# A change to a kernel

A Trainium2 kernel in raw Bass. Each change is traced through the code before it is run; then its result is given, and at the end why.

## The inputs

From the reference program:

~~~python
D_MODEL = 1024
BATCH = 1
SEQ = 1024
DEPTH = 2
N_META = 16
HEAD_DIM = 64
N_Q_HEADS = 16
N_KV_HEADS = 4
Q_PER_KV = N_Q_HEADS // N_KV_HEADS
D_ATTN = N_Q_HEADS * HEAD_DIM
D_KV = N_KV_HEADS * HEAD_DIM
WINDOW = 128
BLOCK = 128
ROPE_THETA = 10000.0
ATTN_SCALE = HEAD_DIM ** -0.5
NEG_INF = -1e30
D_SSM = D_MODEL // 2
SSM_GROUP = 16
N_SSM_GROUPS = D_SSM // SSM_GROUP
SSM_STATE = 64
DT_MIN = 1e-3
DT_MAX = 1e-1
D_FF = 4 * D_MODEL
RMS_EPS = 1e-6
D_IN = D_SSM + D_ATTN + 2 * D_KV + 2 * D_MODEL
kernel_name = "hybrid_s5_swa_sink_gated_block"
_drawn_inputs = setup_inputs
def setup_inputs(seed: int = 0) -> dict:
    key = jax.random.key(seed)
    ks = jax.random.split(key, 24)
    f32 = jnp.float32
    def nrm(k, shape, std):
        return std * jax.random.normal(k, shape, f32)
    G, N, C = N_SSM_GROUPS, SSM_STATE, SSM_GROUP
    a_im_init = math.pi * jnp.arange(N, dtype=f32)[None, None, :]
    return {
        "x": nrm(ks[0], (BATCH, SEQ, D_MODEL), 1.0),
        "meta_tokens": nrm(ks[1], (N_META, D_MODEL), 1.0),
        "norm_mix_pre": 1.0 + nrm(ks[2], (DEPTH, D_MODEL), 0.02),
        "norm_mix_post": 1.0 + nrm(ks[3], (DEPTH, D_MODEL), 0.02),
        "norm_mlp_pre": 1.0 + nrm(ks[4], (DEPTH, D_MODEL), 0.02),
        "norm_mlp_post": 1.0 + nrm(ks[5], (DEPTH, D_MODEL), 0.02),
        "w_in": nrm(ks[6], (DEPTH, D_MODEL, D_IN), D_MODEL ** -0.5),
        "ssm_a_re": -0.5 + nrm(ks[7], (DEPTH, G, N), 0.01),
        "ssm_a_im": a_im_init + nrm(ks[8], (DEPTH, G, N), 0.01),
        "ssm_log_dt": jax.random.uniform(ks[9], (DEPTH, G), f32, math.log(DT_MIN), math.log(DT_MAX)),
        "ssm_b_re": nrm(ks[10], (DEPTH, G, N, C), (2.0 * C) ** -0.5),
        "ssm_b_im": nrm(ks[11], (DEPTH, G, N, C), (2.0 * C) ** -0.5),
        "ssm_c_re": nrm(ks[12], (DEPTH, G, C, N), 0.5),
        "ssm_c_im": nrm(ks[13], (DEPTH, G, C, N), 0.5),
        "ssm_d": nrm(ks[14], (DEPTH, G, C), 1.0),
        "w_glu": nrm(ks[15], (DEPTH, D_SSM, D_SSM), D_SSM ** -0.5),
        "b_glu": nrm(ks[16], (DEPTH, D_SSM), 0.01),
        "attn_sinks": nrm(ks[17], (DEPTH, N_Q_HEADS), 0.5),
        "w_o_ssm": nrm(ks[18], (DEPTH, D_SSM, D_MODEL), D_SSM ** -0.5),
        "w_o_attn": nrm(ks[19], (DEPTH, D_ATTN, D_MODEL), D_ATTN ** -0.5),
        "w_out": nrm(ks[20], (DEPTH, D_MODEL, D_MODEL), D_MODEL ** -0.5),
        "w_up": nrm(ks[21], (DEPTH, D_MODEL, D_FF), D_MODEL ** -0.5),
        "w_down": nrm(ks[22], (DEPTH, D_FF, D_MODEL), D_FF ** -0.5),
    }
def setup_inputs(seed=0):
    import zlib
    import numpy as np
    out = dict(_drawn_inputs(seed))
    spreads = {}
    factors = {'norm_mix_post': 3.07,
     'norm_mlp_pre': 8.975,
     'norm_mlp_post': 9.74,
     'ssm_a_re': 64.0,
     'b_glu': 8.0,
     'attn_sinks': 8.0}
    for name, (base, spread) in spreads.items():
        noise = np.random.default_rng([zlib.crc32(name.encode()), seed]).standard_normal(out[name].shape)
        drawn = base * np.exp(spread * noise) if base else spread * noise
        out[name] = __import__('jax').numpy.asarray(drawn.astype(out[name].dtype))
    for name, factor in factors.items():
        out[name] = (out[name] * factor).astype(out[name].dtype)
    return out
~~~

## The kernel

This version passes the check below. Parts that the changes do not touch are left out, as marked.

~~~python
from contextlib import ExitStack
import numpy as np
import concourse.bass as bass
from concourse import mybir
P = 128
D = 1024
SEQ = 1024
NMETA = 16
DEPTH = 2
KD = D // P
L = SEQ + NMETA
NC3 = 3
CW = 348
LP = NC3 * CW
NBLK = SEQ // P
# ... lines 16 to 30 left out
KEYS = 288
KOFF = 144
NEG = -1e30
# ... lines 34 to 40 stand in the diff
ALU = mybir.AluOpType
ACT = mybir.ActivationFunctionType
AX = mybir.AxisListType
ds = bass.ds
def a_use(s):
# ... lines 46 to 55 stand in the diff
    if s < 60:
# ... lines 57 to 63 stand in the diff
        base = (nc.sbuf_base + 31) // 32 * 32
        def at(name, shape, off, dt=F32):
            return nc.alloc_sbuf_tensor_at(name, shape, dt, offset=base + 4 * off, align_bytes=4)
        TL = KD * LP
        HH, HL = at("h_hi", [P, KD, LP], 0, F32R), at("h_lo", [P, KD, LP], TL, F32R)
        XO = at("x_old", [P, KD, LP], TL)
        BH, BL = at("b_hi", [P, KD, LP], 2 * TL, F32R), at("b_lo", [P, KD, LP], 3 * TL, F32R)
        X, XR = at("x_res", [P, KD, LP], 4 * TL), at("z2_split", [P, KD, LP], 4 * TL, F32R)
        WRAW = at("w_raw", [P, 2, KD, P], 5 * TL)
        WHI, WLO = at("w_hi", [P, 2, KD, P], 5 * TL + 2048, F32R), at("w_lo", [P, 2, KD, P], 5 * TL + 4096, F32R)
        M0 = 5 * TL + 6144
        ident = at("ident", [P, P], M0)
# ... lines 76 to 79 left out
        mask0 = at("mask0", [P, NMETA], M0 + 360)
        bgluh = at("bgluh", [P, DEPTH, 4], M0 + 376)
        stat = at("att_stat", [P, 6, NH], M0 + 384)
        M1 = M0 + 480
        MT = at("m_tiles", [P, 4, LP], M1)
        s_sb = at("s_sb", [P, 4, KEYS], M1)
        mask_cur = at("mask_cur", [P, KEYS], M1 + 1152)
        mask_rest = at("mask_rest", [P, KEYS], M1 + 1440)
        pt_sb = at("pt_sb", [P, 2, 4, P], M1 + 1728)
        PW = at("pw", [P, CT + 1, NP, 2], M1 + 2752)
        PWs = at("pw_s", [P, CT + 1, NP, 2], M1 + 3040)
        P8 = at("p8", [P, RUN + 1, NP, 2], M1 + 3328)
        P8s = at("p8_s", [P, RUN + 1, NP, 2], M1 + 3776)
        FB = at("f_b", [P, NP, 2], M1 + 4224)
        FBs = at("f_bs", [P, NP, 2], M1 + 4256)
        BB = at("b_bar", [P, 4, 2, CG], M1 + 4288)
        T1p = at("pool_t1", [P, P], M1 + 4416)
        T2p = at("pool_t2", [P, P], M1 + 4544)
        pm_sb = at("pm_sb", [P, 4, 32], M1 + 4672)
        assert M0 + 480 + 4800 <= (nc.sbuf_usable_end - base) // 4 - 8, (M1 + 4672, nc.sbuf_usable_end - base)
        QY = at("qy", [P, KD, LP], 2 * TL)
        R1 = 3 * TL
        cosb, sinb = at("cosb", [P, LP], R1), at("sinb", [P, LP], R1 + LP)
        rot = at("rot", [P, LP], R1 + 2 * LP)
        rt1, rt2 = at("rt1", [P, LP], R1 + 3 * LP), at("rt2", [P, LP], R1 + 4 * LP)
        ut = at("u_tok", [P, LP], R1 + 5 * LP)
        ust = at("u_stage", [P, 2, CT, NCH], R1 + 6 * LP)
        Uch = at("u_chunk", [P, 8, NCH], R1)
        St = at("s5_state", [P, 4, 2, NCH + 1], R1 + 1040)
        MinT = at("m_in_t", [P, 4, 2, CT * CG], R1 + 2088)
        Min = at("m_in", [P, 4, 2, P], R1 + 3112)
        Mtoe = at("m_toe", [P, 8, P], R1 + 4136)
        W9 = at("w9", [P, 4, 2, (CT + 1) * CG], R1 + 5160)
        dsk = at("d_skip", [P, 8], R1 + 6312)
        Gs = at("g_small", [P, 8, P], R1 + 2088)
        nv, ny, nt, rstd = (at(f"n_{k}", [P, LP], 2 * TL + i * LP) for i, k in enumerate(("v", "y", "t", "rstd")))
        sqr = at("sq_ring", [P, 2, LP], 2 * TL + 4 * LP)
        nx = at("n_x", [P, 2, LP], 2 * TL + 6 * LP)
        R2 = 4 * TL
        kbuf = at("kbuf", [P, 2, KOFF + SEQ], R2)
        Vb = at("vb", [P, NBLK + 1, 256], R2 + 2336)
        vmeta = at("vmeta", [P, 256], R2 + 4640)
        kst = at("kst", [P, NKV, KEYS], R2 + 4896)
        qst = at("qst", [P, KD, P], R2 + 6048)
        vst = at("vst", [P, 2, 256], R2 + 7072)
        ptm_sb = at("ptm_sb", [P, 4, P], R2 + 7584)
        Bx = at("b_raw", [P, 4, 2, CG], R2 + 8096)
# ... lines 127 to 132 stand in the diff
        PB = ctx.enter_context(nc.psum_tensor("ps_b", [P, 3, 512], F32))
        PC = ctx.enter_context(nc.psum_tensor("ps_c", [P, 2, 512], F32))
        PS = [PB[:, 0, :], PB[:, 1, :]]
# ... lines 136 to 140 left out
        xd = dram("x_spill", (KD, P, LP))
        gd = dram("gate_spill", (16, P, LP))
        ud = dram("u_spill", (512, CT, NCH))
        yd = dram("y_spill", (512, CT, NCH))
        def sem(name):
            return ctx.enter_context(nc.semaphore(name))
# ... lines 147 to 149 left out
        w_hi = sem("w_hi")
        w_split = sem("w_split")
        strip_done = sem("strip_done")
        free_a = sem("free_a")
# ... lines 154 to 170 left out
        tab_loaded = sem("tab_loaded")
        u_copied = sem("u_copied")
        u_stored = [sem("u_stored0"), sem("u_stored1")]
# ... lines 174 to 180 stand in the diff
        m_ready = sem("m_ready")
        exp_done = sem("exp_done")
        p_ready = sem("p_ready")
# ... lines 184 to 188 left out
        m0_done = [sem(f"meta_{k}") for k in ("scores", "max", "exp", "p", "tr", "pt", "pv", "y")]
# ... lines 190 to 235 left out
        def v3(t):
            return t.rearrange("p (c w) -> p c w", c=NC3)
        def pset(s):
            return PA if a_use(s) is not None else PB
        @block.sync
        def _(sp):
            sp.dma_start(ident[:, :], ident_t).then_inc(const_loaded, 16)
            sp.dma_start(XT[0:NMETA, 0, :], meta).then_inc(xtok_loaded, 16)
# ... lines 244 to 250 left out
            sp.dma_start(mask0[0:NMETA, :], mask0_t).then_inc(const_loaded, 16)
            sp.wait_ge(w_split, 1)
            sp.dma_start(WRAW[:, 0, :, :], W["w_in"][0:D, 0:P].rearrange("(k p) c -> p k c", p=P)).then_inc(w_loaded[0], 16)
            with sp.Fori(0, DEPTH) as l:
                S = l * STRIPS
                def strip(s, par, rows, row0, col0, ks):
                    sp.wait_ge(w_split, s + 1)
                    sp.sem_inc(passed, 1)
# ... lines 259 to 283 left out
                for k in range(2):
                    sp.wait_ge(u_stored[k], 16 * (2 * l + 2) + 16)
                sp.sem_inc(passed, 1)
                coef_loads(l * NB)
                def attention_loads(i, last=False):
# ... lines 289 to 292 left out
                    sp.sem_inc(passed, 1)
# ... lines 294 to 298 left out
                    sp.sem_inc(passed, 1)
# ... lines 300 to 315 left out
                def x_old(t, strips_done, j):
                    sp.wait_ge(strip_done, S + strips_done + 2)
                    sp.wait_ge(x_stored, 16 * ((1 + j) * KD + 16 * l))
                    sp.sem_inc(passed, 1)
# ... lines 320 to 340 left out
        def _(pe):
            pe.sem_inc(strip_done, 2)
            pe.sem_inc(sq_used, 2)
            pe.sem_inc(tr_done, 1)
            pe.wait_ge(const_loaded, 16 * 14)
            pe.wait_ge(xtok_loaded, 16 * (NBLK + 1))
            for k in range(KD):
                ps, fr = (PA, free_a) if k % 2 == 0 else (PB, free_b)
# ... lines 349 to 351 left out
                pe.transpose(ps[:, 2, 0:NMETA], XT[0:NMETA, 0, k * P:(k + 1) * P],
                             ident[0:NMETA, 0:NMETA]).then_inc(init_tr, 1)
            def pre_stats(q0):
                for k in range(KD):
                    pe.wait_ge(sq_ready, q0 + k + 1)
                    for c in range(NC3):
                        mm = pe.matmul(PA[:, c, 0:CW], ones[:, :], sqr[:, k % 2, c * CW:(c + 1) * CW],
                                       start=(k == 0), stop=(k == KD - 1))
                    mm.then_inc(sq_used, 1)
            pe.wait_ge(free_a, A_INIT + 1)
            pre_stats(0)
            with pe.Fori(0, DEPTH) as l:
                S, A, B = l * STRIPS, l * A_PER + A_INIT, l * B_PER + B_INIT
                def post_stats(a, n):
                    pe.wait_ge(free_a, A + a + 1)
                    pe.wait_ge(mix_acc, l * 16 + n + 1)
                    for c in range(NC3):
                        mm = pe.matmul(PA[:, c, 0:CW], ones[:, :], MT[:, 0, c * CW:(c + 1) * CW], start=True, stop=True)
                    mm.then_inc(stat_done, 1)
                def ksteps(ps, par, ks, rh, rl, k0, total, waits=None):
                    for k in ks:
                        if waits:
                            waits(k)
                        for t, (w, r) in enumerate(((WHI, rh), (WHI, rl), (WLO, rh))):
                            for c in range(NC3):
                                mm = pe.matmul(ps[:, c, 0:CW], w[:, par, k, :], r[:, k0 + k, c * CW:(c + 1) * CW],
                                               start=(k == 0 and t == 0), stop=(k == total - 1 and t == 2))
                    return mm
                def take(s_static, s, i2):
                    pe.wait_ge(w_split, S + s + 3)
                    if a_use(s_static) is not None:
                        pe.wait_ge(free_a, A + a_use(s_static) + i2 + 1)
                    else:
                        pe.wait_ge(free_b, B + b_use(s_static) + i2 + 1)
                def strips(s0, n, total, rh, rl, extra=0, waits=None):
                    with pe.Fori(0, n // 2) as i:
                        for par in range(2):
                            take(s0 + par, extra * 16 + s0 + 2 * i + par, i + extra * 8)
                            ksteps(pset(s0 + par), par, range(total), rh, rl, 0, total, waits).then_inc(strip_done, 1)
# ... lines 391 to 405 stand in the diff
                for h in range(NH):
# ... lines 407 to 413 stand in the diff
                for h in range(NH):
                    mm = pe.transpose(PT[0][0:NMETA, h * 16:(h + 1) * 16], pflat[0:NMETA, h * 16:(h + 1) * 16],
                                      ident[0:NMETA, 0:NMETA])
                mm.then_inc(m0_done[4], 1)
                pe.wait_ge(m0_done[5], l + 1)
                pe.sem_inc(passed, 1)
                ptm = pt_sb[:, 0, 0:2, :].rearrange("p a b -> p (a b)").rearrange("p (v j g q) -> p v g j q", v=4, j=2, g=2)
                for kv in range(NKV):
                    for g in range(2):
                        mm = pe.matmul(PO[HD * g:HD * g + HD, kv * 32:kv * 32 + 32], vmeta[0:NMETA, kv * HD:(kv + 1) * HD],
                                       ptm[0:NMETA, kv, g, :, :], start=True, stop=True)
                mm.then_inc(m0_done[6], 1)
# ... lines 426 to 435 left out
                def transposes(un, ev=None):
# ... lines 437 to 439 left out
                    for g in range(4):
                        pe.transpose(PT[0][:, g * P:(g + 1) * P], s_sb[:, g, 32:160], ident[:, :])
                        pe.transpose(PT[1][:, g * P:(g + 1) * P], s_sb[:, g, 160:288], ident[:, :])
                    pe.wait_ge(y_out, un + 1)
                    pe.transpose(PO[:, 256:384], pm_sb[:, :, :].rearrange("p a b -> p (a b)"), ident[:, :]).then_inc(tr_done, 1)
# ... lines 445 to 454 left out
                def banks_free(un):
# ... lines 456 to 458 left out
                    pe.sem_inc(passed, 1)
# ... lines 460 to 490 left out
                def s5_c(b):
                    pe.wait_ge(s5_scan, b + 1)
                    pe.wait_ge(toe_loaded, 128 * (b + 1))
                    pe.sem_inc(passed, 1)
# ... lines 495 to 502 left out
                pe.wait_ge(m0_done[7], l + 1)
                pe.sem_inc(passed, 1)
                def attention(i, first=False):
                    b = l * NB + i
                    for u8 in range(8):
                        kv = u8 % NKV
                        un = l * 32 + 8 * i + u8
                        ev = {0: (s5_ev, 3 * b + 1), 3: (s5_ev, 3 * b + 2), 4: (s5_ev, 3 * b + 3)}
                        if not first:
                            ev[1] = (s5_out_ev, b)
                        scores(un, kv, 2 * i + u8 // NKV, ev.get(u8 - 1))
# ... lines 514 to 520 stand in the diff
                        if u8 == 0:
                            s5_a0(b, un)
                        elif u8 == 1 and not first:
                            banks_free(un)
# ... lines 525 to 536 left out
                strips(S_OA, 2, KD, HH, HL, waits=lambda k: pe.wait_ge(ys_ready, l * KD + k + 1))
# ... lines 538 to 542 left out
                ksteps(PA, 0, range(KD), HH, HL, 0, KD).then_inc(strip_done, 1)
                pe.wait_ge(s5_out_ev, NB * (l + 1))
                take(S_OA + 3, S_OA + 3, 0)
                ksteps(PB, 1, range(KD), HH, HL, 0, KD).then_inc(strip_done, 1)
                strips(S_OA + 4, 4, KD, HH, HL)
                zl = BL[:, 4:8, :]
                strips(S_GLU, 4, 4, BL, zl, waits=lambda k: pe.wait_ge(z_ready, l * 4 + k + 1))
                strips(S_OS, 8, 4, XR, XR[:, 4:8, :], waits=lambda k: pe.wait_ge(z2_ready, l * 4 + k + 1))
                strips(S_OUT, 8, KD, BH, BL, waits=lambda k: pe.wait_ge(mg_ready, l * KD + k + 1))
                post_stats(A_POST1, 8)
                take(S_FF, S_FF, 0)
                pe.wait_ge(free_b, B + B_PRE2 + 1)
                for k in range(KD):
                    pe.wait_ge(h_ready, l * 16 + 8 + k + 1)
                    mm = ksteps(PA, 0, [k], HH, HL, 0, KD)
                    if k == KD - 1:
                        mm.then_inc(strip_done, 1)
                    pe.wait_ge(sq_ready, l * 16 + 8 + k + 1)
                    for c in range(NC3):
                        mm = pe.matmul(PB[:, c, 0:CW], ones[:, :], sqr[:, k % 2, c * CW:(c + 1) * CW],
                                       start=(k == 0), stop=(k == KD - 1))
                    mm.then_inc(sq_used, 1)
                def quarter(q, first=False):
                    if first:
                        take(S_FF + 1, S_FF + 1, 0)
                        ksteps(PB, 1, range(KD), HH, HL, 0, KD).then_inc(strip_done, 1)
                        strips(S_FF + 2, 6, KD, HH, HL)
                    else:
                        strips(S_FF, 8, KD, HH, HL, extra=q)
# ... lines 572 to 576 left out
                post_stats(A_POST2, 16)
                pe.wait_ge(free_a, A + A_PER + 1)
                pre_stats(l * 16 + 16)
            A, B = DEPTH * A_PER + A_INIT, DEPTH * B_PER + B_INIT
            pe.wait_ge(x_ready, 16 * DEPTH + 1)
            for n in range(NBLK):
                ps, fr, u0 = (PA, free_a, A) if n % 2 == 0 else (PB, free_b, B)
                pe.wait_ge(fr, u0 + n // 2 + 1)
                for k in range(KD):
                    mm = pe.transpose(ps[:, k // 4, (k % 4) * P:(k % 4 + 1) * P],
                                      X[:, k, NMETA + n * P:NMETA + (n + 1) * P], ident[:, :])
                mm.then_inc(out_tr, 1)
        @block.scalar
        def _(act):
# ... lines 591 to 601 stand in the diff
            act.wait_ge(pool_init, 1)
            for k in range(KD):
                ps, fr = (PA, free_a) if k % 2 == 0 else (PB, free_b)
                act.wait_ge(init_tr, k + 1)
                act.activation(X[:, k, NMETA:L].rearrange("p (c w) -> p c w", c=2), ps[:, 0:2, :], ACT.Copy)
                act.activation(X[:, k, 0:NMETA], ps[:, 2, 0:NMETA], ACT.Copy).then_inc(fr, 1)
# ... lines 608 to 612 left out
                act.activation(sqr[:, k % 2, :], X[:, k, :], ACT.Square).then_inc(sq_ready, 1)
            for k in range(KD):
                square(k, 0)
# ... lines 616 to 623 stand in the diff
                    act.wait_ge(sums, n)
                    act.activation(v3(ny[:, :]), ps[:, :, 0:CW], ACT.Ln, scale=1.0 / D, bias=EPS).then_inc(ln_done, 1)
                    act.drain()
                    act.activation(ny[:, :], ny[:, :], ACT.Exp, scale=-0.5).then_inc(rs0_done, 1)
                rsqrt0(sq_used, l * 16 + KD + 2, PA)
                for k in range(KD):
                    act.wait_ge(hx_ready, l * 8 + k + 1)
                    act.activation(HH[:, k, :], nx[:, k % 2, :], ACT.Copy).then_inc(hx_hi, 1)
                with act.Fori(0, 2) as i:
                    for par in range(2):
                        nxt(S_U + par, i)
                        act.wait_ge(strip_done, S + S_U + par + 2 * i + 3)
                        act.activation(v3(ut[:, :]), pset(par)[:, :, 0:CW], ACT.Copy).then_inc(freed(par), 1)
                        act.drain()
                        act.wait_ge(u_stored[par], 16 * (2 * l + i) + 16)
                        act.activation(ust[:, par, :, :], ut[:, 0:L].rearrange("p (j t) -> p t j", t=CT),
                                       ACT.Copy).then_inc(u_copied, 1)
                        act.wait_ge(u_copied, l * 4 + 2 * i + par + 1)
                        act.dma_start(ud[ds((2 * i + par) * P, P), :, :], ust[:, par, :, :]).then_inc(u_stored[par], 16)
# ... lines 643 to 647 left out
                with act.Fori(0, 5) as i:
                    for par in range(2):
                        nxt(S_Q + par, i)
                        act.wait_ge(strip_done, S + S_Q + par + 2 * i + 3)
                        act.wait_ge(rope_done, l * 10 + 2 * i + par + 1)
                        for qd in range(4):
# ... lines 654 to 668 stand in the diff
                        mm = act.activation(kst[HD * dh:HD * dh + HD, sh::2, 0:NMETA],
                                            kbuf[HD * sh:HD * sh + HD, :, 0:NMETA], ACT.Copy)
                mm.then_inc(stage_qk, 1)
                def stage(n):
                    act.activation(qst[:, :, :], QY[:, :, ds(NMETA + n * P, P)], ACT.Copy)
                    for sh in range(2):
                        for dh in range(2):
# ... lines 676 to 681 stand in the diff
                act.activation(stat[0:NMETA, 5, :], stat[0:NMETA, 4, :], ACT.Exp).then_inc(m0_done[2], 1)
                act.wait_ge(m0_done[4], l + 1)
                act.activation(pt_sb[0:NMETA, 0, 0:2, :], PT[0][0:NMETA, 0:256].rearrange("p (a b) -> p a b", a=2),
                               ACT.Copy).then_inc(m0_done[5], 1)
                act.wait_ge(m0_done[6], l + 1)
                def s5_outputs(i):
                    b = l * NB + i
                    act.wait_ge(s5_out, b + 1)
                    for p in (2, 3, 0, 1):
                        g0 = 4 * (p % 2) + p // 2
                        mm = act.activation(Uch[:, g0:g0 + 3:2, :], BK4[p][:, 0:2 * NCH].rearrange(
                            "p (a b) -> p a b", a=2), ACT.Copy)
# ... lines 694 to 698 left out
                def attention(i, first=False, last=False):
                    b = l * NB + i
                    for u8 in range(8):
# ... lines 702 to 708 left out
                        if kv == NKV - 1 and not (last and u8 == 7):
                            act.wait_ge(scores_done, 4 * un + 4)
                            stage(2 * i + (u8 + 1) // NKV)
                        gi = u8 // 2
                        if u8 % 2 == 0:
                            w_high((S + S_G + gi + 4 * i + 1, S2 + S_G // 2 + (gi + 1) // 2 + 2 * i), (gi + 1) % 2)
                        else:
# ... lines 716 to 722 stand in the diff
                            for ri in range(2):
                                for g2 in range(2):
                                    src = PS[0][NS * g2:NS * g2 + NS, ri * P:(ri + 1) * P].rearrange(
                                        "q (p g c) -> q p g c", p=4, g=2)[:, :, g2, :]
                                    mm = act.activation(Cc[NS * g2:NS * g2 + NS, :, ri, :], src, ACT.Copy,
# ... lines 728 to 731 left out
                        elif u8 == 3:
                            act.wait_ge(s5_pe, 3 * b + 2)
                            for hf in range(2):
                                act.activation(Gs[0:CG, hf::2, :],
                                               PT[hf][0:CG, :].rearrange("p (a b) -> p a b", a=4), ACT.Copy)
                            act.activation(Min[:, :, :, :].rearrange("q p r w -> q (p r w)").rearrange("q (c w) -> q c w", c=2),
                                           PB[:, 0:2, :], ACT.Copy).then_inc(s5_ev, 1)
                        elif u8 == 4:
                            act.wait_ge(s5_pe, 3 * b + 3)
                            for p in (2, 3, 0, 1):
                                mm = act.activation(St[:, p, :, 1:NCH + 1], BK4[p][:, 0:2 * NCH].rearrange(
                                    "p (a b) -> p a b", a=2), ACT.Copy)
                            mm.then_inc(s5_ev, 1)
                        if kv == 0:
                            act.wait_ge(pv_done, un + 1)
                            act.activation(vst[:, :, :], Vb[:, ds(2 * i + u8 // 4, 2), :], ACT.Copy)
                        act.wait_ge(tr_done, un + 2)
                        act.activation(pt_sb[:, 0, :, :], PT[0].rearrange("p (a b) -> p a b", a=4), ACT.Copy)
# ... lines 750 to 756 stand in the diff
                attention(NB - 1, last=True)
                act.wait_ge(strip_done, S + 31 + 3)
                for k in range(KD):
                    act.wait_ge(y_out, l * 32 + 30 + k // 2)
                    act.activation(HH[:, k, :], QY[:, k, :], ACT.Copy).then_inc(ys_hi, 1)
                for par in range(2):
                    nxt(S_OA + par, 0)
                s5_outputs(NB - 1)
                def gelu(i):
# ... lines 766 to 771 left out
                    act.activation(BL[:, ds(i, 1), :], X[:, ds(4 + i, 1), :], ACT.Copy, scale=0.5).then_inc(ev_hi, 1)
                with act.Fori(1, 4) as i:
                    for par in range(2):
                        nxt(S_OA + par, i)
                    gelu(i - 1)
# ... lines 777 to 783 stand in the diff
                                       ).then_inc(freed(par), 1)
                        act.wait_ge(ev_f, l * EVF + 4 + 2 * i + par + 1)
# ... lines 786 to 792 stand in the diff
                act.sem_inc(passed, 1)
                with act.Fori(0, 4) as i:
                    for par in range(2):
                        nxt(S_OUT + par, i)
                        act.wait_ge(strip_done, S + S_OUT + par + 2 * i + 3)
                        act.wait_ge(mix_acc, l * 16 + 2 * i + par + 1)
                        act.activation(v3(MT[:, 1, :]), pset(par)[:, :, 0:CW], ACT.Square).then_inc(mix_sq, 1)
                        act.activation(X[:, ds(2 * i + par, 1), :].rearrange("p o (c w) -> p (o c) w", c=NC3),
                                       pset(par)[:, :, 0:CW], ACT.Copy).then_inc(freed(par), 1)
                nxt(S_FF, 0)
                rsqrt0(stat_done, l * 2 + 1, PA)
                for k in range(KD):
                    act.wait_ge(x_ready, l * 16 + k + 2)
                    act.activation(HH[:, k, :], X[:, k, :], ACT.Identity,
# ... lines 807 to 810 left out
                def up_strip(q, par, i):
# ... lines 812 to 815 left out
                    act.activation(BH[:, ds(2 * i + par, 1), :], MT[:, 3:4, :], ACT.Copy).then_inc(ev_hi, 1)
                def mlp(q, first=False, last=False):
                    if first:
                        up_strip(0, 0, 0)
                        nxt(S_FF + 1, 0)
                        up_strip(0, 1, 0)
                    with act.Fori(int(first), 4) as i:
                        for par in range(2):
                            nxt(S_FF + par, i + 8 * q)
                            up_strip(q, par, i)
                    with act.Fori(0, 4) as i:
                        for par in range(2):
                            nxt(S_FF + 8 + par, i + 8 * q)
                            if last:
                                t = 2 * i + par
                                if par == 0:
                                    act.wait_ge(free_a, A + a_use(S_FF + 8) + 8 * q + i + 2)
# ... lines 833 to 840 left out
                rsqrt0(stat_done, l * 2 + 2, PA)
# ... lines 842 to 845 left out
            for n in range(NBLK):
# ... lines 847 to 849 left out
                ps, fr, u0 = (PA, free_a, DEPTH * A_PER + A_INIT) if n % 2 == 0 else (PB, free_b, DEPTH * B_PER + B_INIT)
                act.activation(OT[:, n % 2, :].rearrange("p (c w) -> p c w", c=2), ps[:, 0:2, :], ACT.Copy).then_inc(fr, 1)
                act.wait_ge(fr, u0 + n // 2 + 2)
                act.dma_start(out[n * P:(n + 1) * P, :], OT[:, n % 2, :]).then_inc(out_stored[n % 2], 16)
            for k in range(2):
                act.wait_ge(out_stored[k], 16 * (NBLK // 2))
# ... lines 856 to 858 left out
            for k in range(2):
                act.wait_ge(u_stored[k], 16 * 2 * DEPTH + 16)
        @block.vector
        def _(dve):
            dve.sem_inc(w_split, 2)
            dve.sem_inc(free_a, 1)
            dve.sem_inc(free_b, 1)
            dve.sem_inc(rope_done, 1)
            dve.sem_inc(stt_done, 2)
# ... lines 868 to 876 stand in the diff
                                         op1=ALU.subtract).then_inc(done, 1)
            w_low(0, 0)
            dve.wait_ge(const_loaded, 16 * 14)
            with dve.Fori(0, DEPTH) as l:
                S = l * STRIPS
                A, B = l * A_PER + A_INIT, l * B_PER + B_INIT
                def freed(s):
                    return free_a if a_use(s) is not None else free_b
                def rsqrt(ps, freed, r, rstd):
                    dve.wait_ge(ln_done, l * 4 + r + 1)
                    dve.tensor_scalar(v3(nv[:, :]), ps[:, :, 0:CW], 1.0 / D, EPS, ALU.mult, ALU.add).then_inc(freed, 1)
# ... lines 888 to 897 left out
                def post_norm(j, gi, r, pre=None):
                    rsqrt(PA, free_a, r, rstd[:, :])
                    lag = 3
                    for k in range(KD + (lag if pre is not None else 0)):
                        if k < KD:
                            dve.scalar_tensor_tensor(out=X[:, k, :], in0=X[:, k, :], scalar=gain(gi, k), in1=rstd[:, :],
                                                     op0=ALU.mult, op1=ALU.mult).then_inc(post_scaled, 1)
                        if pre is not None and k >= lag:
                            t = k - lag
                            dve.wait_ge(hx_hi, l * 16 + 8 + t + 1)
                            split_low(HL[:, t, :], X[:, t, :], HH[:, t, :], gain(pre, t), h_ready)
                rsqrt(PA, free_a, 0, rstd[:, :])
                for k in range(KD + 1):
# ... lines 911 to 915 left out
                    if k > 0:
                        dve.wait_ge(hx_hi, l * 16 + k)
                        split_low(HL[:, k - 1, :], nx[:, (k - 1) % 2, :], HH[:, k - 1, :], 1.0, h_ready)
                with dve.Fori(0, 2) as i:
                    for par in range(2):
                        w_low(S + S_U + par + 1 + 2 * i, (par + 1) % 2)
                dve.wait_ge(tab_loaded, 64 * (l + 1))
                dve.sem_inc(passed, 1)
                def rope(par, i, s0, tile, dst):
                    w_low(S + s0 + par + 1 + 2 * i, (par + 1) % 2)
                    dve.drain()
                    dve.wait_ge(rot_ready, 4 * (l * 10 + tile + 1))
                    dve.tensor_tensor(v3(rt1[:, :]), pset(par)[:, :, 0:CW], v3(cosb[:, :]), ALU.mult).then_inc(freed(par), 1)
                    dve.tensor_tensor(rt2[:, :], rot[:, :], sinb[:, :], ALU.mult)
                    dve.drain()
                    for o, c0, c1 in dst:
                        mm = dve.tensor_tensor(o, rt1[:, c0:c1], rt2[:, c0:c1], ALU.add)
                    mm.then_inc(rope_done, 1)
                with dve.Fori(0, 4) as i:
                    for par in range(2):
                        rope(par, i, S_Q, 2 * i + par, [(QY[:, ds(2 * i + par, 1), :].rearrange("p o w -> p (o w)"), 0, LP)])
                dve.wait_ge(x_stored, 16 * (KD + 16 * l))
                for par in range(2):
                    rope(par, 0, S_K, 8 + par, [(kbuf[:, par, 0:NMETA], 0, NMETA), (kbuf[:, par, KOFF:], NMETA, L)])
                for par in range(2):
                    w_low(S + S_V + par + 1, (par + 1) % 2)
                pflat = s_sb[0:NMETA, :, :].rearrange("p a b -> p (a b)")[:, 0:256].rearrange("p (h k) -> p h k", h=NH)
                st0 = [stat[0:NMETA, r, :] for r in range(6)]
                sk0 = sink[0:NMETA, ds(l, 1), :].rearrange("p a b -> p (a b)")
                dve.wait_ge(m0_done[0], l + 1)
                for e in range(2):
                    dve.scalar_tensor_tensor(out=pflat[:, e::2, :], in0=PS[e][0:NMETA, 0:P].rearrange("p (h k) -> p h k", h=NH // 2),
                                             scalar=SCALE, in1=mask0[0:NMETA, :].unsqueeze(1).to_broadcast([NMETA, NH // 2, NMETA]),
                                             op0=ALU.mult, op1=ALU.add)
                dve.drain()
                dve.tensor_reduce(st0[0], pflat, AX.X, ALU.max)
# ... lines 952 to 954 left out
                dve.tensor_tensor(pflat, pflat, st0[1].unsqueeze(2).to_broadcast([NMETA, NH, NMETA]), ALU.subtract)
                dve.tensor_tensor(st0[4], sk0, st0[1], ALU.subtract).then_inc(m0_done[1], 1)
                dve.wait_ge(m0_done[2], l + 1)
# ... lines 958 to 963 left out
                dve.tensor_tensor(pflat, pflat, st0[1].unsqueeze(2).to_broadcast([NMETA, NH, NMETA]), ALU.mult).then_inc(m0_done[3], 1)
                dve.wait_ge(m0_done[6], l + 1)
                dve.tensor_copy(QY[:, :, 0:NMETA], PO[:, 0:P].rearrange("p (t q) -> p t q", t=KD)).then_inc(m0_done[7], 1)
                def y_store(un, kv, n):
                    dve.wait_ge(pv_done, un + 2)
                    dve.tensor_copy(QY[:, 2 * kv:2 * kv + 2, ds(NMETA + n * P, P)],
                                    PO[:, 0:256].rearrange("p (a b) -> p a b", a=2)).then_inc(y_out, 1)
                def attention(i, first=False):
                    for u8 in range(8):
# ... lines 973 to 988 left out
                        if u8 % 2 == 1:
                            gi = u8 // 2
# ... lines 991 to 1010 left out
                y_store(l * 32 + 31, NKV - 1, NBLK - 1)
                with dve.Fori(0, KD) as k:
                    dve.wait_ge(ys_hi, l * KD + k + 1)
                    split_low(HL[:, ds(k, 1), :], QY[:, ds(k, 1), :], HH[:, ds(k, 1), :], 1.0, ys_ready)
                def m1(i):
                    for par in range(2):
                        w_low(S + S_OA + par + 1 + 2 * i, (par + 1) % 2)
                        t = 2 * i + par
                        dve.wait_ge(strip_done, S + S_OA + t + 3)
                        dve.wait_ge(gate_loaded[par], 16 * (l * 8 + i + 1))
                        dve.scalar_tensor_tensor(out=QY[:, ds(t, 1), :].rearrange("p o (c w) -> p (o c) w", c=NC3),
                                                 in0=v3(MT[:, par, :]), scalar=1.0, in1=pset(par)[:, :, 0:CW],
                                                 op0=ALU.add, op1=ALU.mult).then_inc(freed(par), 1)
# ... lines 1024 to 1037 left out
                dve.memset(X[:, 4:8, L:LP], 0.0)
                with dve.Fori(1, 4) as i:
                    m1(i)
                    gelu(i - 1)
                gelu(3)
# ... lines 1043 to 1049 stand in the diff
                        else:
                            dve.wait_ge(free_b, B + b_use(S_GLU + 1) + i + 2)
                        dve.scalar_tensor_tensor(out=MT[:, 3:4, :], in0=MT[:, 2:3, :], scalar=1.0, in1=X[:, ds(4 + k, 1), :],
                                                 op0=ALU.add, op1=ALU.mult).then_inc(ev_f, 1)
                        dve.wait_ge(ev_hi, l * EVH + 4 + k + 1)
                        split_low(XR[:, ds(4 + k, 1), :], MT[:, 3:4, :], XR[:, ds(k, 1), :], 0.25, z2_ready)
# ... lines 1056 to 1062 stand in the diff
                                                 in1=pset(par)[:, :, 0:CW], op0=ALU.add, op1=ALU.mult).then_inc(freed(par), 1)
                        dve.drain()
                        dve.tensor_tensor(MT[:, 3:4, :], MT[:, 2:3, :], QY[:, ds(t, 1), :], ALU.add).then_inc(ev_f, 1)
                        dve.wait_ge(ev_hi, l * EVH + 8 + t + 1)
                        split_low(BL[:, ds(t, 1), :], MT[:, 3:4, :], BH[:, ds(t, 1), :], 0.5, mg_ready)
                with dve.Fori(0, 4) as i:
                    for par in range(2):
                        w_low(S + S_OUT + par + 1 + 2 * i, (par + 1) % 2)
                w_low(S + S_FF + 1, 1)
                post_norm(0, 1, 1, pre=2)
                rsqrt(PB, free_b, 2, MT[:, 0, :])
                def up_strip(q, par, i):
                    t = 2 * i + par
                    dve.wait_ge(strip_done, S + S_FF + t + 16 * q + 3)
                    dve.scalar_tensor_tensor(out=v3(MT[:, 2, :]), in0=pset(par)[:, :, 0:CW], scalar=0.0,
                                             in1=v3(MT[:, 0, :]), op0=ALU.max, op1=ALU.mult).then_inc(relu_done, 1)
                    dve.drain()
                    dve.sem_inc(freed(par), 1)
                    dve.wait_ge(ev_hi, l * EVH + 16 + q * 8 + t + 1)
                    split_low(BL[:, ds(t, 1), :], MT[:, 3:4, :], BH[:, ds(t, 1), :], 1.0, hid_ready)
                def mlp(q, first=False):
                    if first:
                        up_strip(0, 0, 0)
                        w_low(S + S_FF + 2, 0)
                        up_strip(0, 1, 0)
                    with dve.Fori(int(first), 4) as i:
                        for par in range(2):
                            w_low(S + S_FF + par + 1 + 2 * i + 16 * q, (par + 1) % 2)
                            up_strip(q, par, i)
                    dve.wait_ge(acc_done, l + 1)
                    dve.sem_inc(passed, 1)
                    with dve.Fori(0, 4) as i:
                        for par in range(2):
                            t = 2 * i + par
                            w_low(S + S_FF + 8 + par + 1 + 2 * i + 16 * q, (par + 1) % 2)
                            dve.wait_ge(strip_done, S + S_FF + 8 + t + 16 * q + 3)
                            xt = X[:, ds(t, 1), :].rearrange("p o (c w) -> p (o c) w", c=NC3)
                            dve.tensor_tensor(xt, xt, pset(par)[:, :, 0:CW], ALU.add).then_inc(freed(par), 1)
# ... lines 1101 to 1105 left out
        def _(pool):
            def await_(s, v):
                pool.wait_ge(s, v)
                pool.sem_inc(passed, 1)
            pool.sem_inc(mix_acc, 1)
            pool.sem_inc(x_ready, 1)
            pool.sem_inc(y_stored, 128)
# ... lines 1113 to 1115 left out
            pool.sem_inc(pool_init, 1)
# ... lines 1117 to 1123 left out
            with pool.Fori(0, DEPTH) as l:
                await_(h_ready, l * 16 + 8)
                await_(x_stored, 16 * (KD + 16 * l))
                pool.memset(kbuf[:, :, NMETA:KOFF], 0.0).then_inc(pool_init, 1)
                pool.memset(kst[:, :, :], 0.0).then_inc(pool_init, 1)
                pool.memset(Vb[:, 0, :], 0.0).then_inc(pool_init, 1)
                pool.memset(vmeta[:, :], 0.0).then_inc(pool_init, 1)
# ... lines 1131 to 1160 left out
                pool.sem_inc(s5_e[0], 1)
# ... lines 1162 to 1225 left out
                for k in range(2):
                    await_(u_stored[k], 16 * (2 * l + 2) + 16)
# ... lines 1228 to 1236 left out
                def input_matrices(i):
# ... lines 1238 to 1246 left out
                    pool.sem_inc(s5_min, 1)
                def batch(i):
# ... lines 1249 to 1256 left out
                    pool.sem_inc(s5_w, 1)
# ... lines 1258 to 1289 left out
                    pool.sem_inc(s5_scan, 1)
# ... lines 1291 to 1298 left out
                A, B = l * A_PER + A_INIT, l * B_PER + B_INIT
# ... lines 1300 to 1306 left out
                with pool.Fori(1, 4) as i:
                    for par in range(2):
                        await_(free_a if par == 0 else free_b,
                                     (A + a_use(S_OA) if par == 0 else B + b_use(S_OA + 1)) + i + 1)
                        gate(8 + 2 * i + par, par)
                for par in range(2):
                    await_(free_a if par == 0 else free_b,
                                 (A + a_use(S_OA) if par == 0 else B + b_use(S_OA + 1)) + 4 + 1)
                    gate(par, par)
                with pool.Fori(1, 4) as i:
                    for par in range(2):
                        await_(free_a if par == 0 else free_b,
# ... lines 1319 to 1374 left out
~~~

## The check

Each version is built for the chip and then run in the instruction-level simulator with its race detector on. The run must end, and the outputs must be finite and agree with the reference within bounds. A version can fail by a data race, a semaphore race, a deadlock, NaN or inf, wrong values, a read of memory that it has not written, or a refusal by the build. The simulator fills memory that was never written with NaN and refuses most reads of bytes that still belong to an earlier tile.

## Change 1, to the kernel above

~~~diff
--- before.py
+++ after.py
@@ -34,7 +34,7 @@
 S_U, S_Q, S_K, S_V, S_G = 0, 4, 12, 14, 16
 S_OA, S_GLU, S_OS, S_OUT, S_FF = 32, 40, 44, 52, 60
 STRIPS = 124
-A_PER, B_PER = 73, 55
+A_PER, B_PER = 75, 55
 A_INIT, B_INIT = 4, 4
 F32 = mybir.dt.float32
 F32R = mybir.dt.float32r
@@ -46,10 +46,10 @@
     if s < 16:
         return 1 + s // 2 if s % 2 == 0 else None
     if s < 32:
-        return 9 + s - 16
+        return 11 + s - 16
     if s < 60:
-        return 25 + (s - 32) // 2 if s % 2 == 0 else None
-    return 40 + (s - 60) // 2 if s % 2 == 0 else None
+        return 27 + (s - 32) // 2 if s % 2 == 0 else None
+    return 42 + (s - 60) // 2 if s % 2 == 0 else None
 def b_use(s):
     if s < 16:
         return (s - 1) // 2
@@ -57,7 +57,7 @@
         return 8 + (s - 33) // 2
     return 23 + (s - 61) // 2
 EVF, EVH = 16, 48
-A_PRE1, A_POST1, B_PRE2, A_POST2 = 0, 39, 22, 72
+A_PRE1, A_VT, A_POST1, B_PRE2, A_POST2 = 0, 9, 41, 22, 74
 def build(nc, x, meta, norms, w_in, a_re, a_im, log_dt, b_re, b_im, c_re, c_im, d_skip, w_glu, b_glu, sinks,
           w_o_ssm, w_o_attn, w_out, w_up, w_down, cos_t, sin_t, mask_t, mask0_t, ident_t, out):
     with ExitStack() as ctx:
@@ -127,6 +127,7 @@
         Cc = at("c_conj", [P, 4, 2, CG], R2 + 8224)
         gst = at("gate_stage", [P, LP], R1 + 6320)
         Craw = at("c_raw", [P, 2, P], R1 + 7364)
+        vt = [at("v_feat0", [P, LP], R1 + 6320), at("v_feat1", [P, LP], M1)]
         XT = at("x_tok", [P, NBLK + 1, D], 0)
         OT = at("o_tok", [P, 2, D], 0)
         PA = ctx.enter_context(nc.psum_tensor("ps_a", [P, 3, 512], F32))
@@ -174,7 +175,7 @@
         rot_ready = sem("rot_ready")
         rope_done = sem("rope_done")
         pool_init = sem("pool_init")
-        v_ready = sem("v_ready")
+        v_tr = sem("v_tr")
         stage_qk = sem("stage_qk")
         scores_done = sem("scores_done")
         stt_done = sem("stt_done")
@@ -391,15 +392,14 @@
                 strips(S_U, 14, KD, HH, HL, waits=lambda k: pe.wait_ge(h_ready, l * 16 + k + 1))
                 for par in range(2):
                     take(S_V + par, S_V + par, 0)
-                    ps = pset(S_V + par)
-                    for n in range(NBLK + 1):
-                        t0 = NMETA + n * P if n < NBLK else 0
-                        dst = ps[:, n // 4, (n % 4) * P:(n % 4 + 1) * P]
-                        for k in range(KD):
-                            for t, (w, r) in enumerate(((WHI, HH), (WHI, HL), (WLO, HH))):
-                                mm = pe.matmul(dst, r[:, k, t0:t0 + P], w[:, par, k, :],
-                                               start=(k == 0 and t == 0), stop=(k == KD - 1 and t == 2))
-                    mm.then_inc(strip_done, 1)
+                    ksteps(pset(S_V + par), par, range(KD), HH, HL, 0, KD).then_inc(strip_done, 1)
+                def v_tokens(par):
+                    pe.wait_ge(free_a, A + A_VT + par + 1)
+                    for n in range(NBLK):
+                        pe.transpose(PA[:, n // 4, (n % 4) * P:(n % 4 + 1) * P],
+                                     vt[par][:, NMETA + n * P:NMETA + (n + 1) * P], ident[:, :])
+                    pe.transpose(PA[0:NMETA, 2, 0:P], vt[par][:, 0:NMETA], ident[:, :]).then_inc(v_tr, 1)
+                v_tokens(0)
                 pe.wait_ge(stage_qk, l * 9 + 1)
                 pe.wait_ge(free_b, B + 8 + 1)
                 pe.sem_inc(passed, 1)
@@ -407,7 +407,8 @@
                     kv, hb = h // 4, HD * (h % 2)
                     mm = pe.matmul(PS[h % 2][0:NMETA, (h // 2) * 16:(h // 2 + 1) * 16], QY[hb:hb + HD, h // 2, 0:NMETA],
                                    kst[hb:hb + HD, kv, 0:NMETA], start=True, stop=True)
-                mm.then_inc(m0_done[0], 1)
+                v_tokens(1)
+                pe.sem_inc(m0_done[0], 1)
                 pe.wait_ge(m0_done[3], l + 1)
                 pe.sem_inc(passed, 1)
                 pflat = s_sb[:, :, :].rearrange("p a b -> p (a b)")
@@ -514,7 +515,7 @@
                         gi = u8 // 2
                         if u8 % 2 == 0:
                             pe.wait_ge(w_split, S + S_G + gi + 4 * i + 3)
-                            pe.wait_ge(free_a, A + 9 + gi + 4 * i + 1)
+                            pe.wait_ge(free_a, A + a_use(S_G) + gi + 4 * i + 1)
                             ksteps(PA, gi % 2, range(0, 4), HH, HL, 0, KD)
                         else:
                             ksteps(PA, gi % 2, range(4, 8), HH, HL, 0, KD).then_inc(strip_done, 1)
@@ -591,11 +592,11 @@
             for k in range(2):
                 act.sem_inc(u_stored[k], 16)
             act.sem_inc(g_stored, 16)
-            def w_high(s, par):
+            def w_high(s, par, ks=KD):
                 s2 = s[1]
                 act.wait_ge(w_loaded[par], 16 * (s2 + 1))
                 act.wait_ge(strip_done, s[0] + 1)
-                act.activation(WHI[:, par, :, :], WRAW[:, par, :, :], ACT.Copy).then_inc(w_hi, 1)
+                act.activation(WHI[:, par, 0:ks, :], WRAW[:, par, 0:ks, :], ACT.Copy).then_inc(w_hi, 1)
             w_high((0, 0), 0)
             act.wait_ge(const_loaded, 16 * 14)
             act.activation(bgluh[:, :, :], bglu[:, :, :], ACT.Copy, scale=0.5)
@@ -616,8 +617,8 @@
             with act.Fori(0, DEPTH) as l:
                 S, S2 = l * STRIPS, l * (STRIPS // 2)
                 A, B = l * A_PER + A_INIT, l * B_PER + B_INIT
-                def nxt(s, i):
-                    w_high((S + s + 1 + 2 * i, S2 + (s + 1) // 2 + i), (s + 1) % 2)
+                def nxt(s, i, ks=KD):
+                    w_high((S + s + 1 + 2 * i, S2 + (s + 1) // 2 + i), (s + 1) % 2, ks)
                 def freed(s):
                     return free_a if a_use(s) is not None else free_b
                 def rsqrt0(sums, n, ps):
@@ -654,15 +655,6 @@
                             o, r = 32 * qd, 32 * (qd ^ 1)
                             act.activation(v3(rot[o:o + 32, :]), pset(par)[r:r + 32, :, 0:CW], ACT.Copy).then_inc(rot_ready, 1)
                 act.wait_ge(pool_init, l * 5 + 6)
-                for par in range(2):
-                    nxt(S_V + par, 0)
-                    act.wait_ge(strip_done, S + S_V + par + 3)
-                    ps = pset(par)
-                    act.activation(Vb[:, 1:NBLK + 1, par * P:(par + 1) * P],
-                                   ps[:, 0:2, :].rearrange("p c (n w) -> p (c n) w", n=4), ACT.Copy)
-                    for g in range(4):
-                        mm = act.activation(vmeta[32 * g:32 * g + NMETA, par * P:(par + 1) * P], ps[0:NMETA, 2, 0:P], ACT.Copy)
-                    mm.then_inc(freed(par), 1)
                 act.wait_ge(rope_done, l * 10 + 11)
                 for sh in range(2):
                     for dh in range(2):
@@ -676,6 +668,21 @@
                             mm = act.activation(kst[HD * dh:HD * dh + HD, sh::2, 32:KEYS],
                                                 kbuf[HD * sh:HD * sh + HD, :, ds(NMETA + n * P, 2 * P)], ACT.Copy)
                     mm.then_inc(stage_qk, 1)
+                for k in range(2):
+                    act.wait_ge(u_stored[k], 16 * (2 * l + 2) + 16)
+                for par in range(2):
+                    nxt(S_V + par, 0)
+                    act.wait_ge(strip_done, S + S_V + par + 3)
+                    act.activation(v3(vt[par][:, :]), pset(par)[:, :, 0:CW], ACT.Copy).then_inc(freed(par), 1)
+                    if par == 0:
+                        stage(0)
+                for par in range(2):
+                    act.wait_ge(v_tr, l * 2 + par + 1)
+                    act.activation(Vb[:, 1:NBLK + 1, par * P:(par + 1) * P],
+                                   PA[:, 0:2, :].rearrange("p c (n w) -> p (c n) w", n=4), ACT.Copy)
+                    for g in range(4):
+                        mm = act.activation(vmeta[32 * g:32 * g + NMETA, par * P:(par + 1) * P], PA[0:NMETA, 2, 0:P], ACT.Copy)
+                    mm.then_inc(free_a, 1)
                 pflat = s_sb[:, :, :].rearrange("p a b -> p (a b)")
                 act.wait_ge(m0_done[1], l + 1)
                 act.activation(pflat[0:NMETA, 0:256], pflat[0:NMETA, 0:256], ACT.Exp)
@@ -716,7 +723,7 @@
                             act.wait_ge(strip_done, S + S_G + gi + 4 * i + 3)
                             act.wait_ge(g_stored, 16 * (l * 16 + 4 * i + gi) + 16)
                             act.activation(v3(gst[:, :]), PA[:, :, 0:CW], ACT.Tanh, scale=0.5).then_inc(free_a, 1)
-                            act.wait_ge(free_a, A + 9 + gi + 4 * i + 2)
+                            act.wait_ge(free_a, A + a_use(S_G) + gi + 4 * i + 2)
                             act.dma_start(gd[ds(4 * i + gi, 1), :, :].rearrange("o p w -> p (o w)"), gst[:, :]).then_inc(g_stored, 16)
                         if u8 == 0:
                             act.wait_ge(s5_pe, 3 * b + 1)
@@ -750,7 +757,6 @@
                         for g in range(4):
                             mm = act.activation(ptm_sb[32 * g:32 * g + 32, g, :], PO[32 * g:32 * g + 32, 256:384], ACT.Copy)
                         mm.then_inc(pt_act, 1)
-                stage(0)
                 attention(0, first=True)
                 with act.Fori(1, NB - 1) as i:
                     attention(i)
@@ -777,7 +783,7 @@
                 gelu(3)
                 with act.Fori(0, 2) as i:
                     for par in range(2):
-                        nxt(S_GLU + par, i)
+                        nxt(S_GLU + par, i, 4)
                         act.wait_ge(strip_done, S + S_GLU + par + 2 * i + 3)
                         act.activation(v3(MT[:, 2, :]), pset(par)[:, :, 0:CW], ACT.Tanh, scale=0.5,
                                        bias=bgluh[:, ds(l, 1), ds(2 * i + par, 1)].rearrange("p a b -> p (a b)")
@@ -786,7 +792,7 @@
                         act.activation(XR[:, ds(2 * i + par, 1), :], MT[:, 3:4, :], ACT.Copy, scale=0.25).then_inc(ev_hi, 1)
                 with act.Fori(0, 4) as i:
                     for par in range(2):
-                        nxt(S_OS + par, i)
+                        nxt(S_OS + par, i, KD if par else 4)
                         act.wait_ge(ev_f, l * EVF + 8 + 2 * i + par + 1)
                         act.activation(BH[:, ds(2 * i + par, 1), :], MT[:, 3:4, :], ACT.Copy, scale=0.5).then_inc(ev_hi, 1)
                 act.wait_ge(mg_ready, l * KD + KD)
@@ -868,9 +874,9 @@
             dve.sem_inc(y_out, 1)
             dve.sem_inc(hid_ready, 1)
             dve.sem_inc(pv_done, 1)
-            def w_low(s, par):
+            def w_low(s, par, ks=KD):
                 dve.wait_ge(w_hi, s + 1)
-                dve.tensor_tensor(WLO[:, par, :, :], WRAW[:, par, :, :], WHI[:, par, :, :].bitcast(F32),
+                dve.tensor_tensor(WLO[:, par, 0:ks, :], WRAW[:, par, 0:ks, :], WHI[:, par, 0:ks, :].bitcast(F32),
                                   ALU.subtract).then_inc(w_split, 1)
             def split_low(lo, src, hi, scale, done):
                 dve.scalar_tensor_tensor(out=lo, in0=src, scalar=scale, in1=hi.bitcast(F32), op0=ALU.mult,
@@ -1043,7 +1049,7 @@
                 with dve.Fori(0, 2) as i:
                     for par in range(2):
                         k = 2 * i + par
-                        w_low(S + S_GLU + par + 1 + 2 * i, (par + 1) % 2)
+                        w_low(S + S_GLU + par + 1 + 2 * i, (par + 1) % 2, 4)
                         dve.drain()
                         if par == 0:
                             dve.wait_ge(free_a, A + a_use(S_GLU) + i + 2)
@@ -1056,7 +1062,7 @@
                 with dve.Fori(0, 4) as i:
                     for par in range(2):
                         t = 2 * i + par
-                        w_low(S + S_OS + par + 1 + 2 * i, (par + 1) % 2)
+                        w_low(S + S_OS + par + 1 + 2 * i, (par + 1) % 2, KD if par else 4)
                         dve.wait_ge(strip_done, S + S_OS + t + 3)
                         dve.wait_ge(gate_loaded[par], 16 * (l * 8 + 4 + i + 1))
                         dve.scalar_tensor_tensor(out=v3(MT[:, 2, :]), in0=v3(MT[:, par, :]), scalar=1.0,
~~~

### Trace

1. Hunks in diff order.
- `A_PER` 73→75; `a_use` shifts +2 from strip 16 on; `A_VT = 9`, `A_POST1` 39→41, `A_POST2` 72→74.
- New `vt`: `v_feat0` at `R1 + 6320` (the bytes of `gst`), `v_feat1` at `M1` (the bytes of `s_sb` and `MT`).
- Semaphore `v_ready` becomes `v_tr`.
- PE: the V strips become feature-major `ksteps`. `v_tokens(par)` transposes `vt[par]` into PA banks 0-2.
- PE: the increment of `m0_done[0]` leaves the last score matmul and becomes `pe.sem_inc(m0_done[0], 1)` after `v_tokens(1)`.
- PE and ACT gates: literal 9 becomes `a_use(S_G)`.
- ACT: `w_high`/`nxt` take `ks`; the V evacuation moves after the meta `kst` copy; `stage(0)` moves ahead of meta attention; `u_stored` waits are added.
- DVE: `w_low` takes `ks`; the GLU loop passes 4 and the OS loop `KD if par else 4`.

2. Count of PA uses per layer. Use 0 is pre-stats, 1-8 are even strips 0-14, 9-10 are `v_tokens`, 11-26 are the gates, 27-40 are even strips 32-58, 41 is post1, 42-73 are the FF strips and 74 is post2. That is 75, equal to `A_PER`. `a_use(16) = 11`, `a_use(32) = 27` and `a_use(60) = 42` agree. `free_a` starts with 1 from DVE and 4 from the init copies, matching `A_INIT = 4` and the `+ 1` in each wait.

3. Is `vt[0]` complete before PE reads it? `v_tokens(0)` waits `free_a >= A + 10`. With uses 0-8 freed the value is A+10, and the ninth increment is the ACT copy `act.activation(v3(vt[par][:, :]), ...).then_inc(freed(par), 1)`, which writes `vt[0]`. For `vt[1]`, PE waits `free_b >= B + 9`; strips 1,3,...,15 supply eight increments, the last from the copy into `vt[1]`. Both are ordered. `v_tokens(1)` also waits `free_a >= A + 11`, the increment of the last `vmeta` copy for par 0, so PA is not overwritten early.

4. Do other users touch the `vt[0]` bytes? `ust` starts at `R1 + 6264` and overlaps it; the added `act.wait_ge(u_stored[k], 16 * (2 * l + 2) + 16)` covers both stores of this layer. `rt2` ends at `R1 + 5220`, `ut` at 6264, `dsk` at 6320, and `Craw` begins at 7364 = 6320 + 1044. `gst` is next written by a gate Tanh, after ACT has waited `v_tr`. This region closes.

5. Deadlock: strip 14's weights come from `nxt(S_K + 1)`, before the moved code. `rope_done` needs only the RoPE tiles, whose `w_low` inputs are already issued. ACT then runs `nxt(14)`, the copy, `stage(0)`, `nxt(15)`, the copy, and waits `v_tr`. PE reaches `v_tokens(0)` from those copies; `v_tokens(1)` needs `stage_qk >= 9l + 1`, free B and ACT's first evacuation, all supplied without DVE meta work. No cycle appears.

6. The moved `stage(0)` reads `QY` and `kbuf`, both written by RoPE under the earlier `rope_done, l * 10 + 11`. It writes `kst` columns 32-287, while the meta scores read columns 0-15. `stage_qk` still advances nine per layer. Vb and `vmeta` are written after `pool_init, l * 5 + 6`, retained above. PE reads `vmeta` only after `m0_done[5]`, which ACT raises after those copies.

7. Shapes. A transpose of `vt[par][:, 16+128n : 144+128n]` is [128,128] fp32 into PA fp32; eight blocks fill banks 0 and 1. The meta one is [128,16] to [16,128], at `PA[0:NMETA, 2, 0:P]`. Token indices match the old `t0`, and `vmeta` reads 16 rows only. All these operands are legal.

8. Do the 4-step weight splits cover what PE uses? `nxt(S_GLU + par)` prepares strips 41-44; GLU and OS strips take 4 k-steps. `nxt(S_OS + par)` prepares 45-52; par 1 always takes `KD`, including i=3, which prepares strip 52 = `S_OUT` with eight k-steps. DVE's `w_low` uses the same choice. Covered.

9. Now `vt[1]` against `s_sb`. `pflat` is partitions 0-15, floats M1 to M1+256, inside `v_feat1` (M1 to M1+1044). DVE's first `scalar_tensor_tensor(out=pflat[:, e::2, :], in0=PS[e]...)` writes there after `dve.wait_ge(m0_done[0], l + 1)`. For l=0, who raises it to 1? Only `pe.sem_inc(m0_done[0], 1)`, a standalone increment following the nine transposes. The last transpose's own completion increment goes to `v_tr`, which DVE does not wait on.

10. Does that standalone increment mean the transposes have finished? The Trainium skill's PSUM page says the sequencer waits only for earlier instructions to be dispatched, so a semaphore increment on a trailing sequencer instruction can fire while the matmul is in flight; a drain, or an increment on the matmul itself, is needed. PE finishing its matmuls in program order does not help, because the increment is not a matmul. No `pe.drain()` stands in `v_tokens(1)` or between it and the increment. By contrast, DVE's `up_strip` has `dve.drain()` before `dve.sem_inc(freed(par), 1)`.

11. Consequence: DVE may write `pflat` while PE still reads `vt[1]` columns 0-255 on partitions 0-15; the final transpose reads columns 0-15. The scores in `PS[0]`/`PS[1]` also lost their own completion increment, the one DVE's wait rested on. Does anything else order them? PE's wait on `free_a >= A + 11` concerns ACT's PA evacuation, not the score matmuls. ACT's `v_tr` wait does order ACT, but DVE waits on no ACT increment between `m0_done[0]` and its write. Neither pair is closed by a printed line.

12. Weighing. Counts, sizes, weights and deadlock close. The unclosed place is the standalone increment guarding PE's `vt[1]` reads and PB score writes against DVE's write and reads. It is met in layer 0's meta attention, before any wrong value could be compared. A race report there is the forecast; the remaining doubt is whether the simulator treats PE's increment as following completion.

Verdict before the run: it fails with a data race (chance of passing: 25 in 100).

### Result

The version failed with a data race.

~~~text
PsumBankConflict: PSUM bank conflict (core 0): DVE READ(ps_b) and the earlier PE WRITE(ps_b) both use PSUM bank 3, partitions 0-31, and nothing orders them: the earlier instruction is PE instruction #1272 and engine DVE is only synchronized with PE instructions through #1257.
Prior Instruction I-1427 :  PE Matmult out=[dt.float32@ps_b_set+112:[[1536, 16], [1, 16]]] in=[dt.float32@kst_107_set+864:[[1152, 64], [1, 16]], dt.float32@qy_82_set+7308:[[8352, 64], [1, 16]]] start_tensor_calc=True stop_tensor_calc=True tile_size=(64, 32) tile_position=(0, 0) 
Current Instruction I-7721 : DVE TensorScalarPtr wait:S[meta_scores]>=R[DVE_tmp_7602] out=[dt.float32@s_sb_68_set:[[1152, 16], [32, 8], [1, 16]]] in=[dt.float32@ps_b_set:[[1536, 16], [1, 128]], 0.125, dt.float32@mask0_64_set:[[16, 16], [0, 8], [1, 16]]] op0=AluOpType.mult reverse0=False op1=AluOpType.add reverse1=False apply_transpose=False is_tensor_scalar_addr=False is_scalar_tensor_tensor=True is_tensor_tensor_scan=False negate_second_output=False 
~~~

## Trying a fix

Step 10 already found it. The DVE `TensorScalarPtr` waits on `meta_scores` and reads `ps_b`, bank 3; the last score matmul, PE instruction #1272, has no completion increment, so DVE is synchronized only through #1257. The bare `pe.sem_inc(m0_done[0], 1)` supplies none.

~~~diff
--- before.py
+++ after.py
@@ -404,10 +404,10 @@
                 pe.wait_ge(free_b, B + 8 + 1)
                 pe.sem_inc(passed, 1)
+                v_tokens(1)
                 for h in range(NH):
                     kv, hb = h // 4, HD * (h % 2)
                     mm = pe.matmul(PS[h % 2][0:NMETA, (h // 2) * 16:(h // 2 + 1) * 16], QY[hb:hb + HD, h // 2, 0:NMETA],
                                    kst[hb:hb + HD, kv, 0:NMETA], start=True, stop=True)
-                v_tokens(1)
-                pe.sem_inc(m0_done[0], 1)
+                mm.then_inc(m0_done[0], 1)
                 pe.wait_ge(m0_done[3], l + 1)
                 pe.sem_inc(passed, 1)
~~~

The transposes of `vt[1]` now precede the score matmuls, and the last score matmul carries `m0_done[0]`. Since PE matmuls complete in order, that one increment covers both the reads of `vt[1]` and the writes of `ps_b`. The `free_b` wait still precedes `v_tokens(1)`, and its `free_a` wait needs only ACT's first evacuation, so no cycle appears. All counts stay. The remaining risk is a second overlap of the moved V buffers in left-out lines. Chance of passing: 86 in 100.

The patched version passed the check.

The run confirms the reported pair gone and nothing else raised; the patched version was not run on a chip. The patch cures the fault. It gives up starting the scores before ACT's first V evacuation ends. A `pe.drain()` before the standalone increment is another place to mend, untested. The cause calls #1272 "the last score matmul", but output column 112 in `PS[0]` is head 14; head 15 is last.

## Why change 1 failed

The deciding rule is on the Trainium skill's PSUM page: a sequencer-only increment shows that earlier instructions were dispatched, not that they completed, so the increment belongs on the producing matmul or on a drain. Before the change, `mm.then_inc(m0_done[0], 1)` on head 15 protected the read, since matmuls complete in program order. A chip is exposed too: the same page warns that the increment can fire in flight, and that bank collisions raise an error and spoil reads. No version was run on a chip.

The trace in hindsight. Step 10 decided the case, and steps 9 and 11 hold with it. The result settles the doubt in step 12: the simulator does not take PE's `sem_inc` as following matmul completion.

The message does not name the second exposed access, `pflat` written over `vt[1]`. The patched version closes it with the same increment, because the transposes that read `vt[1]` now come before the score matmul that carries `m0_done[0]`. No run tested that order apart from the score order.

To carry over. When a change moves a semaphore increment from a PE matmul to a standalone `sem_inc` after it, check that each access that the wait must cover is ordered by a completion increment, on its own instruction or on a later PE matmul, or by a drain before the increment. Where a buffer is newly laid over another, such as `vt[1]` over `s_sb`, check also that some such increment or drain shows its last reads complete before the next writer starts.
